# A change to a kernel

A Trainium2 kernel in Tile. Each change is traced through the code before it is run; then its result is given, and at the end why.

## The inputs

From the reference program:

~~~python
D_MODEL = 1024
BATCH = 1
SEQ = 1024
DEPTH = 1
DEC_BATCH = 8
DEC_SEQ = 1
PAST_LEN = 8192
PAGE_SIZE = 128
N_HEADS = 8
HEAD_DIM_K = 128
HEAD_DIM_V = 128
QK_DIM = N_HEADS * HEAD_DIM_K
V_DIM = N_HEADS * HEAD_DIM_V
QKV_DIM = 2 * QK_DIM + V_DIM
SHORT_CONV = 4
CHUNK = 64
CONF_DIM = D_MODEL // 2
CONF_CONV = 31
D_FF = 2816
FFN_CONV = 3
IN_COLS = QKV_DIM + V_DIM + 2 * N_HEADS + 2 * CONF_DIM + 2 * D_MODEL
NORM_EPS = 1e-6
kernel_name = "hybrid_gated_deltanet_conformer_convffn_step"
_first_inputs = setup_inputs
_narrow_inputs = setup_inputs
~~~

The reference program's inputs, by name, type and shape:

~~~text
x_prompt: float32 [1, 1024, 1024]
x_sample: float32 [8, 1, 1024]
state_delta: float32 [1, 8, 8, 128, 128]
state_qkv_conv: float32 [1, 8, 3, 3072]
state_conf_conv: float32 [1, 8, 30, 512]
state_ffn_conv: float32 [1, 8, 2, 5632]
norm_mix_w: float32 [1, 1024]
w_in: float32 [1, 1024, 7184]
conv_qkv_w: float32 [1, 4, 3072]
a_log: float32 [1, 8]
dt_bias: float32 [1, 8]
delta_norm_w: float32 [1, 128]
w_o_delta: float32 [1, 1024, 1024]
conf_conv_w: float32 [1, 31, 512]
conf_conv_b: float32 [1, 512]
conf_ln_w: float32 [1, 512]
conf_ln_b: float32 [1, 512]
w_o_conf: float32 [1, 512, 1024]
w_out: float32 [1, 1024, 1024]
norm_ffn_w: float32 [1, 1024]
w_up: float32 [1, 1024, 5632]
ffn_conv_w: float32 [1, 3, 5632]
ffn_conv_b: float32 [1, 5632]
w_down: float32 [1, 2816, 1024]
norm_final_w: float32 [1024]
~~~

## The kernel

This version passes the check below. Parts that the changes do not touch are left out, as marked.

~~~python
from contextlib import ExitStack
import numpy as np
import concourse.bass as bass
import concourse.tile as tile
from concourse import mybir
F32 = mybir.dt.float32
F32R = mybir.dt.float32r
I32 = mybir.dt.int32
AF = mybir.ActivationFunctionType
ALU = mybir.AluOpType
PSUM = bass.MemoryType.PSUM
DRAM = bass.MemoryType.DRAM
P = 128
D = 1024
KT = D // P
T = 1024
NB = 8
NT = T + NB
TH = 344
NTH = 3
NH = 8
NC = T // P
HB = 32
CONF = 512
CI = CONF // P
CW = 31
SC = 4
FF = 2816
NF = FF // P
FW = 3
EPS = 1e-6
MAGIC = 1597463007.0
# ... lines 33 to 37 left out
C_MEAN = C_X0 + 256
C_N = C_MEAN + 128
# ... lines 40 to 42 left out
C_ALL = C_SUF + 128
IN_SHAPES = dict(
# ... lines 45 to 47 left out
    const=(P, C_ALL), cqw=(P, NH, 3, SC), ccw=(P, CI, CW), ccv=(P, 3, CI), cfw=(P, 2 * NF, FW), cfb=(P, 2 * NF),
    nrm=(P, 3, KT), dnw=(P, 1), bab=(16, 1), alog=(1, NH),
# ... lines 50 to 55 left out
def body(tc, I, O):
    nc = tc.nc
    top = ExitStack()
    R = dict(reuse_waits="tile")
    def mul(out, a, b):
        nc.vector.tensor_tensor(out=out, in0=a, in1=b, op=ALU.mult)
    def add(out, a, b):
        nc.vector.tensor_tensor(out=out, in0=a, in1=b, op=ALU.add)
    def sub(out, a, b):
        nc.vector.tensor_tensor(out=out, in0=a, in1=b, op=ALU.subtract)
    def stt(out, a, s, b, op0, op1):
        nc.vector.scalar_tensor_tensor(out=out, in0=a, scalar=s, in1=b, op0=op0, op1=op1)
    def split(hi, lo, x):
        nc.scalar.copy(hi, x)
        sub(lo, x, hi.bitcast(F32))
    with top:
        top.enter_context(tc.manual_schedule(engines={mybir.EngineType.PE}))
        dram = top.enter_context(tc.tile_pool(name="dram", bufs=1, space=DRAM))
        cp = top.enter_context(tc.tile_pool(name="const", bufs=1, side="left", **R))
        wp = top.enter_context(tc.tile_pool(name="wp", bufs=2, side="left", **R))
        ap = top.enter_context(tc.tile_pool(name="act", bufs=1, side="left", **R))
        mmp = top.enter_context(tc.tile_pool(name="mmp", bufs=2, space=PSUM, **R))
        const = cp.tile([P, C_N], F32, name="const")
        ident = const[:, C_ID:C_ID + P]
        ones = cp.tile([P, P], F32, name="ones")
        nc.vector.memset(ones, 1.0)
        M1 = const[:, C_M1:C_M1 + P]
        M2 = const[:, C_M2:C_M2 + P]
        X0c = const[:, C_X0:C_X0 + 256]
        meanm = const[:, C_MEAN:C_MEAN + P]
        nrm = cp.tile([P, 3, KT], F32, name="nrm")
        th = [(t * TH, TH, TH if t < 2 else T - 2 * TH) for t in range(NTH)]
        def rsqrt(out, x, pool, shape, iters=3):
            t = pool.tile(shape, F32, tag="rs_t", name="rs_t")
            nc.vector.tensor_scalar(out=out.bitcast(I32), in0=x.bitcast(I32), scalar1=-0.5, scalar2=MAGIC,
                                    op0=ALU.mult, op1=ALU.add)
            for _ in range(iters):
# ... lines 93 to 113 stand in the diff
                wlist += [I["wga"][h - 1], I["wga"][h]]
            else:
                wlist += [I["wb"][h // 2], I["wa"][h // 2]]
            if h > 0:
                wlist.append(I["wz"][h - 1])
            wlist += [I["wk"][h], I["wq"][h], I["wv"][h]]
        wlist.append(I["wz"][NH - 1])
# ... lines 121 to 126 stand in the diff
            lo = pool.tile([P, kt, P], F32R, tag=ltag, name="wlo", bufs=bufs)
# ... lines 128 to 138 stand in the diff
                wstate["ready"].append(load_w(wlist[wstate["i"]], wp))
                wstate["i"] += 1
            return wstate["ready"].pop(0)
        bg = []
        def tick():
            for job in list(bg):
                if job["wait"] > 1:
                    job["wait"] -= 1
                    continue
                try:
                    job["wait"] = int(2 * (next(job["gen"]) or 1))
# ... lines 150 to 157 stand in the diff
            while not job["done"]:
                tick()
        def gemm(ps, w, rhs, kt, sel=None):
            wh, wl = w
            rh, rl = rhs
            parts = ((wh, rh), (wl, rh), (wh, rl))
# ... lines 164 to 170 stand in the diff
                                 stop=k == kt - 1 and i == 2)
                if n % 4 == 3:
                    tick()
        def mmtile():
            return mmp.tile([P, TH], F32, tag="mm", name="mm")
        cst = ExitStack()
        cf = cst.enter_context(tc.tile_pool(name="conf", bufs=1, side="left", **R))
        hhi = [ap.tile([P, KT, TH], F32R, tag=f"ahi{t}", name=f"hhi{t}") for t in range(NTH)]
# ... lines 179 to 197 stand in the diff
                nc.tensor.matmul(rb[:, o:o + n], r[0:n, j:j + 1].to_broadcast([n, P]), ident[0:n, 0:n],
                                 start=True, stop=True)
            return rb[:, 0:w]
        cqw = cp.tile([P, NH, 3, SC], F32, name="cqw")
        ccw = cp.tile([P, CI, CW], F32, name="ccw")
        ccv = cp.tile([P, 3, CI], F32, name="ccv")
        dnw = cp.tile([P, 1], F32, name="dnw")
        bab = cp.tile([16, 1], F32, name="bab")
        alog = cp.tile([P, NH], F32, name="alog")
        d_gc = dram.tile([2, NH * NC, P], F32, name="d_gc")
        d_dec = dram.tile([2, NB, NH], F32, name="d_dec")
        d_og = dram.tile([2, NH, P, T], F32, name="d_og")
        d_c = dram.tile([CI, P, T], F32, name="d_c")
        d_ga = dram.tile([KT, P, NT], F32, name="d_ga")
        d_gb = dram.tile([KT, P, NT], F32, name="d_gb")
        d_ch = dram.tile([2, CI, P, NT], F32, name="d_ch")
# ... lines 214 to 222 left out
        sgp = hs.enter_context(tc.tile_pool(name="sgp", bufs=4, side="right", **R))
        hstk = ExitStack()
        flags = dict()
        Xs = []
        hp = hstk.enter_context(tc.tile_pool(name="hp", bufs=1, side="right", **R))
        pst = hs.enter_context(tc.tile_pool(name="pst", bufs=3, space=PSUM, **R))
        psc = hs.enter_context(tc.tile_pool(name="psc", bufs=1, space=PSUM, **R))
        qpo = hp.tile([P, 24, SC - 1], F32, name="qpo")
        cpo = cf.tile([P, CI, CW - 1], F32, name="cpo")
        tt = hp.tile([P, NC, P], F32, name="tt")
# ... lines 233 to 239 stand in the diff
                ((hp, "zT", 2), (hp, "zT", 2), (hp, "pt", 2), (hp, "kt", 1))
# ... lines 241 to 329 stand in the diff
            cum = hp.tile([P, 3, P], F32, tag="kt", name="cum")
            nc.sync.dma_start(cum.rearrange("p a b -> p (a b)"), I["const"][:, C_TRI:C_ALL])
            tri, mid, suf = cum[:, 0], cum[:, 1], cum[:, 2]
            def carve(*sh):
                n = int(np.prod(sh))
# ... lines 335 to 337 left out
            btp = trp()
            btv = btp[:, 0:144].rearrange("p (c e) -> p c e", e=16)
            for c in range(NC):
                nc.tensor.transpose(btv[:, c, :], bas[:, c * P:(c + 1) * P], ident[0:16, 0:16])
            nc.tensor.transpose(btv[0:NB, NC, :], bas[:, T:NT], ident[0:16, 0:16])
            yield 2
            bt = carve(NC + 1, 16)
            nc.vector.memset(bt[:, NC, :], 0.0)
            nc.vector.tensor_copy(bt[:, 0:NC, :], btv[:, 0:NC, :])
            nc.vector.tensor_copy(bt[0:NB, NC, :], btv[0:NB, NC, :])
# ... lines 348 to 354 stand in the diff
            nc.scalar.activation(e, ab, AF.Exp, scale=-1.0)
            nc.vector.tensor_scalar(out=s, in0=e, scalar1=2.0, scalar2=None, op0=ALU.add)
            nc.vector.reciprocal(out=s2, in_=s)
            mul(s, e, s2)
            mul(s2, s, s)
            nc.vector.tensor_scalar(out=pl, in0=s2, scalar1=1.0 / 17, scalar2=None, op0=ALU.mult)
            for d in (15, 13, 11, 9, 7, 5, 3):
                stt(pl, pl, 1.0 / d, s2, ALU.add, ALU.mult)
            stt(pl, pl, 1.0, s, ALU.add, ALU.mult)
            nc.vector.tensor_scalar(out=e, in0=al, scalar1=0.0, scalar2=None, op0=ALU.max)
            stt(pl, pl, 2.0, e, ALU.mult, ALU.add)
            stt(g, pl, -1.0, ng.unsqueeze(1).to_broadcast(sh), ALU.mult, ALU.mult)
# ... lines 367 to 378 left out
            for i, src in enumerate((gcc, gam)):
                rp = trp()
                nc.tensor.transpose(rp[0:NG, 0:P], src.rearrange("p h c -> p (h c)"), ident)
                gr = carve(P)[0:NG]
# ... lines 383 to 392 left out
        def qkv_tile(h, j, dst, sq):
            w = cqw[:, h, j, :]
            raws = []
            def ev(t, ps, t0, n, npr):
                raw = hp.tile([P, SC - 1 + TH], F32, tag="raw", name="raw", bufs=2)
# ... lines 398 to 408 left out
                for i in (2, 1, 0):
                    stt(d, raw[:, i:i + npr], w[:, i:i + 1], d, ALU.mult, ALU.add)
                nc.scalar.activation(d, d, AF.Silu)
            tiles3([(next_w(), ev)])
        def z_tile(h, dst):
            def ev(t, ps, t0, n, npr):
                nc.scalar.activation(dst[:, t0:t0 + npr], ps[:, 0:npr], AF.Silu)
                if t == 2:
                    nc.scalar.activation(zdec[:, h, :], ps[:, npr:n], AF.Silu)
            tiles3([(next_w(), ev)])
        def glu_tiles(i):
            u = cf.tile([P, CW - 1 + T], F32, tag="u", name="u")
            stc = cf.tile([P, NB, CW], F32, tag="stc", name="stc")
# ... lines 422 to 438 stand in the diff
            nc.sync.dma_start(O["cs"][i], stc)
            acc = cf.tile([P, T], F32, tag="cacc", name="cacc")
            nc.scalar.activation(acc, u[:, CW - 1:CW - 1 + T], AF.Identity, bias=ccv[:, 0, i:i + 1],
                                 scale=ccw[:, i, CW - 1:CW])
            for j in range(CW - 1):
                for o in (0, 512):
                    stt(acc[:, o:o + 512], u[:, j + o:j + o + 512], ccw[:, i, j:j + 1], acc[:, o:o + 512], ALU.mult, ALU.add)
                    yield 1 + (j % 3 == 0)
            nc.sync.dma_start(d_c[i], acc)
            mul(stc, stc, ccw[:, i, :].unsqueeze(1).to_broadcast([P, NB, CW]))
            nc.vector.tensor_reduce(out=cdec[:, i, :], in_=stc, op=ALU.add, axis=mybir.AxisListType.X)
            nc.vector.tensor_scalar(out=cdec[:, i, :], in0=cdec[:, i, :], scalar1=ccv[:, 0, i:i + 1], scalar2=None,
                                    op0=ALU.add)
        CP = NT // 4
        def conf_norm():
            for q in range(4):
                t0 = q * CP
                c = cf.tile([P, CI, CP], F32, tag="u", name="c")
                scr = cf.tile([P, 3, CP], F32, tag="cacc", name="cscr")
                s, acc, sq = scr[:, 0], scr[:, 1], scr[:, 2]
                npr = min(CP, T - t0)
# ... lines 460 to 474 left out
                rb = yield from col_rsqrt_g(cf, trp, trp, acc, CP, 1.0 / CONF)
                for i in range(CI):
                    stt(c[:, i, :], c[:, i, :], ccv[:, 1, i:i + 1], rb, ALU.mult, ALU.mult)
                    nc.scalar.activation(c[:, i, :], c[:, i, :], AF.Silu, bias=ccv[:, 2, i:i + 1])
                    oh = cf.tile([P, CP], F32R, tag="stc" if i % 2 else "coh", name="chh")
                    ol = cf.tile([P, CP], F32R, tag="sb" if i % 2 else "col", name="cll")
                    split(oh, ol, c[:, i, :])
                    for x, v in enumerate((oh, ol)):
                        nc.sync.dma_start(d_ch[x, i, :, t0:t0 + CP], v.bitcast(F32))
                    yield
# ... lines 485 to 491 stand in the diff
            tiles3([(next_w(), gate_ev(dst))])
        cs = [slice(c * P, (c + 1) * P) for c in range(NC)]
        def sumsq(src, ss):
            for half in range(2):
                g = trp()
                gv = g.rearrange("p (c i) -> p c i", i=P)
                for i in range(4):
                    nc.tensor.transpose(gv[:, i, :], src[:, cs[half * 4 + i]], ident)
# ... lines 500 to 504 left out
        def delta_a(X):
            h, kT = X["h"], X["kT"]
# ... lines 507 to 512 left out
            sc = hp.tile([P, 4, NC], F32, tag="sc", name="sc", bufs=2)
            brk, c1, nc1g, rqs = [sc[:, i, :] for i in range(4)]
# ... lines 515 to 519 left out
            while h > 0 and "qdone" not in Xs[h - 1]:
# ... lines 521 to 523 left out
            gr = hp.tile([P, NC, P], F32, tag="gr", name="gr")
            nc.sync.dma_start(gr.rearrange("p c i -> p (c i)"),
                              d_gc[0, h * NC:(h + 1) * NC].rearrange("c i -> (c i)").unsqueeze(0).broadcast_to([P, T]))
            yield 2
            while h > 0 and "dt" not in Xs[h - 1]:
                yield
            am = hp.tile([P, NC, P], F32, tag="am", name="am")
# ... lines 531 to 540 stand in the diff
                gv = g.rearrange("p (c i) -> p c i", i=P)
                for i in range(4):
                    c = half * 4 + i
                    nc.tensor.matmul(gv[:, i, :], kT[:, cs[c]], kT[:, cs[c]], start=True, stop=True)
                for i in range(4):
                    c = half * 4 + i
                    stt(am[:, c, :], gv[:, i, :], c1[:, c:c + 1], am[:, c, :], ALU.mult, ALU.mult)
                yield
            for b in range(4):
                nc.sync.dma_start(d_a[b].rearrange("c i j -> i c j"),
                                  am[HB * b:HB * (b + 1), :, HB * b:HB * (b + 1)])
# ... lines 552 to 572 left out
                nc.sync.dma_start(dt[HB * b:HB * (b + 1)].rearrange("p c r -> p (c r)"),
                                  d_x[:, b].rearrange("i c r -> i (c r)"))
            yield 14 if h == NH - 1 else 22 if h == 0 else 18
            X.update(dt=dt, d_x=d_x)
        def delta_q(X):
# ... lines 578 to 592 stand in the diff
            yield 3
            for half in range(2):
                g = trp()
                gv = g.rearrange("p (c i) -> p c i", i=P)
                for i in range(4):
                    c = half * 4 + i
                    nc.tensor.matmul(gv[:, i, :], kT[:, cs[c]], qT[:, cs[c]], start=True, stop=True)
                mul(pt[:, 4 * half:4 * half + 4, :], gv, pt[:, 4 * half:4 * half + 4, :])
                yield
            ss = hp.tile([P, NC], F32, tag="ss", name="ss")
            yield from sumsq(qT, ss)
            nc.vector.tensor_scalar(out=ss, in0=ss, scalar1=EPS, scalar2=None, op0=ALU.add)
# ... lines 605 to 611 stand in the diff
                yield
            am, pt = X["am"], X["pt"]
            brk, c1, nc1g, rqs = X["sc"]
            kt = hp.tile([P, NC, P], F32, tag="kt", name="kt")
            vs = hp.tile([P, NC, P], F32, tag="vs", name="vs")
            for src, dst, scl in ((vT, vs, brk), (kT, kt, eg[:, h, :])):
                for half in range(2):
                    g = trp()
                    gv = g.rearrange("p (c i) -> p c i", i=P)
                    for i in range(4):
                        nc.tensor.transpose(gv[:, i, :], src[:, cs[half * 4 + i]], ident)
# ... lines 623 to 635 left out
            zs = hp.tile([P, NC, HB], F32, tag="zs", name="zs")
            xs = hp.tile([P, NC, HB], F32, tag="xs", name="xs")
            ev, odd = (slice(0, 32), slice(64, 96)), (slice(32, 64), slice(96, 128))
# ... lines 639 to 663 left out
            t1 = hp.tile([64, NC, 64], F32, tag="zs", name="t1")
            z2 = hp.tile([64, NC, 64], F32, tag="xs", name="z2")
# ... lines 666 to 682 left out
            for c in range(NC):
                if c > 0:
                    pk = psc.tile([P, P], F32, tag="ch", name="pk")
# ... lines 686 to 714 left out
        def delta_c(X):
# ... lines 716 to 719 left out
            x = hp.tile([P, NC], F32, tag="fx", name="fx")
# ... lines 721 to 733 left out
            for qr in range(4):
# ... lines 735 to 739 left out
                og = oo[:, 2 * qr:2 * qr + 2, :].rearrange("p c i -> p (c i)")
# ... lines 741 to 807 left out
        def decode_end():
            X = Xs[NH - 1]
# ... lines 810 to 814 left out
            ps3 = trp()
# ... lines 816 to 824 left out
        def og_load():
            slots = (("Sb", "vb"), ("zT", "kT"), ("qT", "pt"), ("gr", "ab"), ("am", "vT"), ("kt", "vs"), ("tt", "kT"),
                     ("qT", "pt"))
            X, W = Xs[NH - 1], Xs[NH - 2]
            ready = (lambda: "dec" in X, lambda: "done" in W and "zT" in X, lambda: "chained" in W,
                     lambda: "qdone" in X and "dt" in X, lambda: "merged" in X) + (lambda: "chained" in X,) * 3
            for h in range(NH):
                while not ready[h]():
                    yield
                for i, og in enumerate((oghi, oglo)):
# ... lines 835 to 841 stand in the diff
                split(oghi[h][:, T:NT], oglo[h][:, T:NT], ogd[:, h, :])
            flags["og"] = True
        jb = []
        def chain_b():
            for h in range(NH):
                while len(Xs) <= h:
                    yield
                yield from delta_b(Xs[h])
# ... lines 850 to 862 stand in the diff
            if h % 2:
                gate(d_ga[h - 1])
                gate(d_ga[h])
            else:
                if conv:
                    finish(conv)
                u, stc = glu_tiles(h // 2)
                conv = spawn(conf_conv(h // 2, u, stc))
            if h == 0:
                spawn(chain_b())
            if h > 0:
                wait_x(h - 3, "done")
# ... lines 875 to 880 left out
            kT = hp.tile([P, T], F32, tag="kT", name="kT", bufs=2)
            qkv_tile(h, 1, kT, sq_)
            X = dict(h=h, kT=kT)
            ja = spawn(delta_a(X))
            qT = hp.tile([P, T], F32, tag="qT", name="qT", bufs=2)
# ... lines 886 to 896 left out
        wait_x(NH - 3, "done")
# ... lines 898 to 902 left out
        def conf_tail():
            while not conv["done"]:
                yield
            yield from conf_norm()
        cj = spawn(conf_tail())
        for m in range(KT):
            gate(d_gb[m])
        while not ("og" in flags and "done" in Xs[NH - 1]):
            tick()
        mhi = [ap.tile([P, KT, TH], F32R, tag=f"ahi{t}", name=f"mhi{t}") for t in range(NTH)]
        mlo = [ap.tile([P, KT, TH], F32R, tag=f"alo{t}", name=f"mlo{t}") for t in range(NTH)]
        c0st = ExitStack()
        chi, clo = [None] * NTH, [None] * NTH
        def load_c0():
# ... lines 917 to 923 stand in the diff
                v[t] = [og[k][:, 0:TH] for k in range(CI * (t - 1), CI * t)]
                for k in range(CI):
                    (nc.sync if t == 1 else nc.sync).dma_start(v[t][k].bitcast(F32), d_ch[i, k, :, t * TH:(t + 1) * TH])
        for m in range(KT):
            w = next_w()
            for t, (t0, n, npr) in enumerate(th):
                sa = sgp.tile([P, TH], F32, tag="sg", name="sga")
# ... lines 931 to 938 stand in the diff
            if m == KT - 2:
                finish(cj)
                cst.close()
                load_c0()
        sas = (("raw", 2), ("zs", 1), ("raw", 2), ("xs", 1))
        for m in range(KT):
            w = next_w()
            for t, (t0, n, npr) in enumerate(th):
                sg = sgp.tile([P, TH], F32, tag="sg", name="sgb")
                nc.sync.dma_start(sg, d_gb[m, :, t0:t0 + TH])
                g, bufs = sas[(NTH * m + t) % 4]
                sa = hp.tile([P, TH], F32, tag=g, name="sa", bufs=bufs)
# ... lines 951 to 959 stand in the diff
        fst = ExitStack()
        rp_ = fst.enter_context(tc.tile_pool(name="res", bufs=1, side="right", **R))
        x1 = [rp_.tile([P, KT, TH], F32, name=f"x1_{t}") for t in range(NTH)]
        nsp = fst.enter_context(tc.tile_pool(name="nsp", bufs=1, side="right", **R))
        mm2 = fst.enter_context(tc.tile_pool(name="mm2", bufs=4, space=PSUM, **R))
        psn2 = fst.enter_context(tc.tile_pool(name="psn2", bufs=1, space=PSUM, **R))
        alt = dict(i=0)
# ... lines 967 to 974 left out
        def sq_acc(t, src, m, key):
# ... lines 976 to 978 left out
            else:
                sq = nsp.tile([P, TH], F32, tag="nsq", name="nsq", bufs=2)
# ... lines 981 to 983 left out
        op_ = ost.enter_context(tc.tile_pool(name="op", bufs=2, side="right", **R))
        wo = [None] * KT
        h2hi, h2lo = [None] * NTH, [None] * NTH
        def norm2(t):
            yield 3
            rb = yield from col_rsqrt_g(nsp, psc_, psb_, nacc[t], TH, 1.0 / D)
# ... lines 990 to 999 left out
        for t, (t0, n, npr) in enumerate(th):
            for m in range(KT):
                if t == 0 and m + 1 < KT:
                    load_wo(m + 1)
                xs = op_.tile([P, TH], F32, tag="xs", name="xs")
# ... lines 1005 to 1028 left out
        def up_mm(i, raw, acc):
            nc.gpsimd.memset(raw[:, 0:FW - 1], 0.0)
            def ev(t, ps, t0, n, npr):
                nc.scalar.copy(raw[:, FW - 1 + t0:FW - 1 + t0 + npr], ps[:, 0:npr])
                nc.scalar.activation(acc[:, t0:t0 + npr], ps[:, 0:npr], AF.Identity, bias=cfb[:, i:i + 1],
                                     scale=cfw[:, i, 2:3])
# ... lines 1035 to 1037 left out
        def up_taps(i, raw, acc, lo=0, hi=T):
# ... lines 1039 to 1082 left out
        def up_last(f):
# ... lines 1084 to 1086 left out
            def act(t):
                lo, hi, end = t * TH, min((t + 1) * TH, T), (t + 1) * TH
# ... lines 1089 to 1093 left out
            for t in range(NTH):
# ... lines 1095 to 1098 left out
                if t == 0:
                    wh = ap.tile([P, 2, KT, P], F32R, tag="ahi0", name="wdh")
                    wl = ap.tile([P, 2, KT, P], F32R, tag="alo0", name="wdl")
                    for i in range(2):
                        wd[f - 1 + i] = split_w(I["wdn"][f - 1 + i], wh[:, i], wl[:, i])
                elif t == 1:
                    yh[f] = ap.tile([P, NT], F32R, tag="ahi1", name="yh")
                    yl[f] = ap.tile([P, NT], F32R, tag="alo1", name="yl")
                    act(0)
                    act(1)
                else:
                    act(2)
# ... lines 1111 to 1117 stand in the diff
            for f in fs:
                whm, wlm = wd[f][0][:, m, :], wd[f][1][:, m, :]
# ... lines 1120 to 1125 stand in the diff
            up_pair(G * g)
            up_pair(G * g + 1)
            if g > 0:
                for m in range(KT):
                    for t in range(NTH):
                        down_mt((G * g - 2, G * g - 1), m, t)
            get_wd(g)
        up_pair(NF - 2)
        up_last(NF - 1)
        nc.sync.dma_start(O["fp"], fpo)
        nc.sync.dma_start(O["fs"], stf)
        def final(t):
            t0, n, _ = th[t]
            yield 1
            rb = yield from col_rsqrt_g(nsp, psc_, psb_, nacc[t], TH, 1.0 / D, 2)
# ... lines 1141 to 1151 stand in the diff
def _const():
    c = np.zeros((P, C_ALL), np.float32)
    i = np.arange(P)
    c[:, C_ID:C_ID + P] = np.eye(P)
# ... lines 1156 to 1158 left out
    x0 = np.zeros((P, HB, 8), np.float32)
    for p in range(P):
        for s in range(8):
            x0[p, 4 * s + p // HB, s] = 1.0
# ... lines 1163 to 1168 left out
def _layout(a):
# ... lines 1170 to 1183 left out
    d = dict(
# ... lines 1185 to 1189 left out
        const=_const(),
# ... lines 1191 to 1193 left out
        nrm=np.stack([chan(a["norm_mix_w"][0]), chan(a["norm_ffn_w"][0]), chan(a["norm_final_w"])], 1),
        dnw=a["delta_norm_w"][0][:, None],
        bab=np.concatenate([np.zeros(8, np.float32), a["dt_bias"][0]])[:, None], alog=a["a_log"],
# ... lines 1197 to 1205 left out
def _unlayout(r):
# ... lines 1207 to 1216 left out
    qs = r["qs"].transpose(1, 2, 0, 3, 4).reshape(P, 24, NB, SC)
# ... lines 1218 to 1227 left out
def kernel(**inputs):
# ... lines 1229 to 1232 left out
    ins = {k: nc.dram_tensor("in_" + k, a.shape, F32, kind="ExternalInput").ap() for k, a in arrays.items()}
# ... lines 1234 to 1238 left out
~~~

## The check

Each version is built for the chip and then run in the instruction-level simulator with its race detector on. The run must end, and the outputs must be finite and agree with the reference within bounds. A version can fail by a data race, a semaphore race, a deadlock, NaN or inf, wrong values, a read of memory that it has not written, or a refusal by the build. The simulator fills memory that was never written with NaN and refuses most reads of bytes that still belong to an earlier tile. Tile gives a tile its slot at its first write; tiles of one tag take their slots in the order in which the code first writes them, while other ready work may be reordered; a deadlock over slots is found when the kernel is built.

## Change 1, to the kernel above

~~~diff
--- before.py
+++ after.py
@@ -93,21 +93,6 @@
                 mul(t, out, out)
                 stt(t, t, -0.5, x, ALU.mult, ALU.mult)
                 stt(out, t, 1.5, out, ALU.add, ALU.mult)
-        def wide_rsqrt(ps, scale, r, x, t):
-            halves = (slice(0, TH // 2), slice(TH // 2, TH))
-            for v in halves:
-                nc.vector.tensor_scalar(out=x[:, v], in0=ps[:, v], scalar1=scale, scalar2=EPS, op0=ALU.mult,
-                                        op1=ALU.add)
-            for v in halves:
-                nc.vector.tensor_scalar(out=r[:, v].bitcast(I32), in0=x[:, v].bitcast(I32), scalar1=-0.5,
-                                        scalar2=MAGIC, op0=ALU.mult, op1=ALU.add)
-            for _ in range(3):
-                for v in halves:
-                    mul(t[:, v], r[:, v], r[:, v])
-                for v in halves:
-                    stt(t[:, v], t[:, v], -0.5, x[:, v], ALU.mult, ALU.mult)
-                for v in halves:
-                    stt(r[:, v], t[:, v], 1.5, r[:, v], ALU.add, ALU.mult)
         wlist = [I["wba"]]
         for h in range(NH):
             if h % 2:
@@ -121,6 +106,7 @@
         for src in ("wgb", "wod", "woc"):
             wlist += [I[src][m] for m in range(KT)]
         wstate = dict(i=0, ready=[], n=len(wlist))
+        weng = dict(e=nc.gpsimd)
         def load_w(src, pool, htag="whi", ltag="wlo", bufs=3):
             kt = src.shape[1]
             hi = pool.tile([P, kt, P], F32R, tag=htag, name="whi", bufs=bufs)
@@ -128,11 +114,11 @@
             return split_w(src, hi, lo)
         def split_w(src, hi, lo):
             kt = src.shape[1]
-            with ExitStack():
-                for k in range(0, kt, 4):
-                    raw = wp.tile([P, 4, P], F32, tag="wraw", name="wraw")
-                    nc.sync.dma_start(raw, src[:, k:k + 4, :])
-                    split(hi[:, k:k + 4], lo[:, k:k + 4], raw)
+            for k in range(0, kt, 4):
+                raw = wp.tile([P, 4, P], F32, tag="wraw", name="wraw")
+                nc.sync.dma_start(raw, src[:, k:k + 4, :])
+                nc.scalar.copy(hi[:, k:k + 4], raw)
+                weng["e"].tensor_tensor(out=lo[:, k:k + 4], in0=raw, in1=hi[:, k:k + 4].bitcast(F32), op=ALU.subtract)
             return hi, lo
         def next_w():
             while wstate["i"] < wstate["n"] and len(wstate["ready"]) < 3:
@@ -150,8 +136,8 @@
                 except StopIteration:
                     job["done"] = True
                     bg.remove(job)
-        def spawn(gen):
-            job = dict(gen=gen, wait=1, done=False)
+        def spawn(gen, wait=1):
+            job = dict(gen=gen, wait=wait, done=False)
             bg.append(job)
             return job
         def finish(job):
@@ -164,7 +150,7 @@
             if sel is None:
                 seq = [(k, i) for k in range(kt) for i in range(3)]
             else:
-                seq = [(k, i) for i in sel for k in range(kt)]
+                seq = [(k, i) for k in range(kt) for i in sel]
             for n, (k, i) in enumerate(seq):
                 lhs, r = parts[i]
                 nc.tensor.matmul(ps, lhs[:, k, :], r(k), start=k == 0 and i == 0,
@@ -179,19 +165,23 @@
         hlo = [ap.tile([P, KT, TH], F32R, tag=f"alo{t}", name=f"hlo{t}") for t in range(NTH)]
         def hrhs(t):
             return (lambda k: hhi[t][:, k, :]), (lambda k: hlo[t][:, k, :])
-        def col_rsqrt_g(pool, ps1, ps2, acc, w, scale, wait=4):
+        def col_rsqrt_g(pool, ps1, ps2, acc, w, scale, wait=4, urgent=False):
             nj = -(-w // P)
             cols = [(j, j * P, min(P, w - j * P)) for j in range(nj)]
             ps = ps1()
-            r = pool.tile([P, nj], F32, tag="nrm_r", name="nrm_r")
-            x = pool.tile([P, nj], F32, tag="nrm_x", name="nrm_x")
+            r = pool.tile([P, nj], F32, tag="nrm_r", name="nrm_r", bufs=2)
+            x = pool.tile([P, nj], F32, tag="nrm_x", name="nrm_x", bufs=2)
             nc.vector.memset(x, 1.0)
+            parts = acc if isinstance(acc, list) else [acc]
             for j, o, n in cols:
-                nc.tensor.matmul(ps[0:n, j:j + 1], acc[:, o:o + n], ones[:, 0:1], start=True, stop=True)
-            for j, o, n in cols:
-                nc.vector.tensor_scalar(out=x[0:n, j:j + 1], in0=ps[0:n, j:j + 1], scalar1=scale, scalar2=EPS,
-                                        op0=ALU.mult, op1=ALU.add)
-            rsqrt(r, x, pool, [P, nj])
+                for i, a in enumerate(parts):
+                    nc.tensor.matmul(ps[0:n, j:j + 1], a[:, o:o + n], ones[:, 0:1], start=i == 0,
+                                     stop=i == len(parts) - 1)
+            with tc.high_priority() if urgent else ExitStack():
+                for j, o, n in cols:
+                    nc.vector.tensor_scalar(out=x[0:n, j:j + 1], in0=ps[0:n, j:j + 1], scalar1=scale, scalar2=EPS,
+                                            op0=ALU.mult, op1=ALU.add)
+                rsqrt(r, x, pool, [P, nj])
             yield wait
             rb = ps2()
             for j, o, n in cols:
@@ -233,7 +223,7 @@
         nc.gpsimd.memset(tt, 0.0)
         def trp():
             return pst.tile([P, 512], F32, tag="tr", name="tr")
-        def load_x(t):
+        def load_x(t, between={}):
             t0 = t * TH
             slots = ((hp, "vs", 1), (hp, "am", 1), (hp, "vb", 1), (hp, "oo", 1)), \
                 ((hp, "vT", 1), (hp, "ab", 1), (hp, "gr", 1), (hp, "Sb", 1)), \
@@ -241,89 +231,140 @@
             xs_ = [p.tile([P, 2, TH], F32, tag=g, name="xt", bufs=b) for p, g, b in slots[t]]
             for k in range(0, KT, 2):
                 nc.sync.dma_start(xs_[k // 2], I["xT"][k:k + 2, :, t0:t0 + TH].rearrange("k p t -> p k t"))
+                if k in between:
+                    between[k]()
             return [xs_[k // 2][:, k % 2, :] for k in range(KT)]
-        def apply1(t, xk, rb):
+        def apply1(t, xk, rb, pk=()):
             for k in range(KT):
                 stt(xk[k], xk[k], nrm[:, 0, k:k + 1], rb, ALU.mult, ALU.mult)
                 nc.scalar.copy(hhi[t][:, k, :], xk[k])
             for k in range(KT):
-                sub(hlo[t][:, k, :], xk[k], hhi[t][:, k, :].bitcast(F32))
-        def sq_sum(xk):
-            acc = hp.tile([P, TH], F32, tag="kT", name="acc", bufs=2)
+                ins = (nc.gpsimd if k in pk else nc.vector).tensor_tensor(
+                    out=hlo[t][:, k, :], in0=xk[k], in1=hhi[t][:, k, :].bitcast(F32), op=ALU.subtract)
+            return ins
+        last = {}
+        def norm1(t, xk, acc, wait):
+            if wait:
+                yield wait
+            rb = yield from col_rsqrt_g(hp, trp, trp, acc, TH, 1.0 / D, 4, True)
+            last[t] = apply1(t, xk, rb, () if t == 1 else (2, 4, 6))
+        w0, w1, w2 = [[wp.tile([P, KT, P], F32R, tag=g, name=g, bufs=3) for g in ("whi", "wlo")] for _ in range(3)]
+        raw0 = [wp.tile([P, 4, P], F32, tag="wraw", name="wraw") for _ in range(2)]
+        raw1 = cf.tile([P, KT, P], F32, tag="cacc", name="raw1")
+        raw2 = hp.tile([P, KT, P], F32, tag="kT", name="raw2", bufs=2)
+        acc1, acc2 = [hp.tile([P, 2, TH], F32, tag="kT", name="accs", bufs=2)[:, i, :] for i in range(2)]
+        acc0 = hp.tile([P, TH], F32, tag="xs", name="acc0")
+        sqt = [hp.tile([P, TH], F32, tag="raw", name="sq", bufs=2) for _ in range(2)]
+        qs = [hp.tile([P, 2, TH], F32, tag="qT", name="sq", bufs=2) for _ in range(2)]
+        sqt += [qs[0][:, 0, :], qs[0][:, 1, :], qs[1][:, 0, :]]
+        acc1b = qs[1][:, 1, :]
+        def raw_load(i):
+            return lambda: nc.sync.dma_start(raw0[i], wlist[0][:, 4 * i:4 * i + 4, :])
+        def sq_add(acc, x, first, eng=nc.gpsimd):
+            if first:
+                nc.scalar.activation(acc, x, AF.Square)
+                return
+            sq = sqt.pop(0)
+            sqt.append(sq)
+            nc.scalar.activation(sq, x, AF.Square)
+            eng.tensor_tensor(out=acc, in0=acc, in1=sq, op=ALU.add)
+        def split_h(w, raw, i):
+            split(w[0][:, 4 * i:4 * i + 4], w[1][:, 4 * i:4 * i + 4], raw)
+        with tc.manual_schedule(engines={mybir.EngineType.DVE, mybir.EngineType.Activation}):
+            dmy = hp.tile([P, 1], F32, tag="fx", name="dmy")
+            nc.scalar.activation(dmy, ones[:, 0:1], AF.Silu)
+            nc.scalar.dma_start(nrm, I["nrm"])
+            x0 = load_x(0, {0: raw_load(0), 4: raw_load(1)})
+            nc.sync.dma_start(raw1, wlist[1])
+            x1_ = load_x(1)
+            nc.sync.dma_start(raw2, wlist[2])
+            nc.sync.dma_start(const, I["const"][:, 0:C_N])
+            x2_ = load_x(2)
             for k in range(KT):
-                if k == 0:
-                    nc.scalar.activation(acc, xk[k], AF.Square)
-                else:
-                    sq = hp.tile([P, TH], F32, tag="qT", name="sq", bufs=2)
-                    nc.scalar.activation(sq, xk[k], AF.Square)
-                    nc.gpsimd.tensor_tensor(out=acc, in0=acc, in1=sq, op=ALU.add)
-            return acc
-        def norm1(t, xk, acc, wait):
-            yield wait
-            rb = yield from col_rsqrt_g(hp, trp, trp, acc, TH, 1.0 / D)
-            apply1(t, xk, rb)
-        with tc.manual_schedule(engines={mybir.EngineType.DVE, mybir.EngineType.Activation}):
-            x0 = load_x(0)
-            raw0 = [wp.tile([P, 4, P], F32, tag="wraw", name="wraw") for _ in range(2)]
+                nc.scalar.activation(hhi[0][:, k, :], x0[k], AF.Copy, scale=nrm[:, 0, k:k + 1])
+                stt(hlo[0][:, k, :], x0[k], nrm[:, 0, k:k + 1], hhi[0][:, k, :].bitcast(F32), ALU.mult, ALU.subtract)
+                if k in (1, 5):
+                    split_h(w0, raw0[k // 4], k // 4)
+                if k % 2:
+                    sq_add(acc0, x0[k - 1], k == 1)
+                    sq_add(acc0, x0[k], False)
             for i in range(2):
-                nc.sync.dma_start(raw0[i], wlist[0][:, 4 * i:4 * i + 4, :])
-            nc.sync.dma_start(nrm, I["nrm"])
-            nc.sync.dma_start(const, I["const"][:, 0:C_N])
-            x1_, x2_ = load_x(1), load_x(2)
-            sp0 = trp()[:, 0:TH]
-            for k in range(0, KT, 2):
-                s0 = hp.tile([P, TH], F32, tag="qT", name="s0", bufs=2)
-                s1 = hp.tile([P, TH], F32, tag="raw", name="s1", bufs=2)
-                nc.scalar.activation(s0, x0[k], AF.Square)
-                mul(s1, x0[k + 1], x0[k + 1])
-                add(s0, s0, s1)
-                nc.tensor.matmul(sp0, ones, s0, start=k == 0, stop=k == KT - 2)
-            w0 = [wp.tile([P, KT, P], F32R, tag=g, name=g, bufs=3) for g in ("whi", "wlo")]
+                split_h(w1, raw1[:, 4 * i:4 * i + 4], i)
+            for k in range(4):
+                sq_add(acc1, x1_[k], k == 0)
+                sq_add(acc1b, x1_[4 + k], k == 0, nc.vector)
             for i in range(2):
-                split(w0[0][:, 4 * i:4 * i + 4], w0[1][:, 4 * i:4 * i + 4], raw0[i])
-            wstate["ready"].append(w0)
-            wstate["i"] = 1
-            acc1 = sq_sum(x1_)
-            rb0 = hp.tile([P, TH], F32, tag="zs", name="rb0")
-            wide_rsqrt(sp0, 1.0 / D, rb0, hp.tile([P, TH], F32, tag="xs", name="rs0"),
-                       hp.tile([P, TH], F32, tag="raw", name="rs0", bufs=2))
-            for k in range(KT):
-                stt(x0[k], x0[k], nrm[:, 0, k:k + 1], rb0, ALU.mult, ALU.mult)
-                nc.scalar.copy(hhi[0][:, k, :], x0[k])
-            wstate["ready"].append(load_w(wlist[1], wp))
-            wstate["i"] = 2
-            for k in range(KT):
-                sub(hlo[0][:, k, :], x0[k], hhi[0][:, k, :].bitcast(F32))
-            acc2 = sq_sum(x2_)
+                nc.scalar.copy(w2[0][:, 4 * i:4 * i + 4], raw2[:, 4 * i:4 * i + 4])
+                nc.gpsimd.tensor_tensor(out=w2[1][:, 4 * i:4 * i + 4], in0=raw2[:, 4 * i:4 * i + 4],
+                                        in1=w2[0][:, 4 * i:4 * i + 4].bitcast(F32), op=ALU.subtract)
+            wstate["ready"] += [w0, w1, w2]
+            wstate["i"] = 3
         for tl, nm in ((bab, "bab"), (cqw, "cqw"), (ccw, "ccw"), (ccv, "ccv"), (dnw, "dnw")):
-            nc.gpsimd.dma_start(tl, I[nm])
-        nc.gpsimd.dma_start(alog, I["alog"].broadcast_to([P, NH]))
-        nj = [spawn(norm1(1, x1_, acc1, 1)), spawn(norm1(2, x2_, acc2, 8))]
+            nc.sync.dma_start(tl, I[nm])
+        nc.sync.dma_start(alog, I["alog"].broadcast_to([P, NH]))
         NG = NH * NC
         bcol = hp.tile([P, NH, NC], F32, name="bcol")
         gcc = hp.tile([P, NH, NC], F32, name="gcc")
         gam = hp.tile([P, NH, NC], F32, name="gam")
         eg = hp.tile([P, NH, NC], F32, name="eg")
         gl = hp.tile([P, NH, NC], F32, name="gl")
-        def tiles3(todo, hook=None):
+        def tiles3(todo):
             for t in range(NTH):
-                if hook:
-                    hook(t)
-                for i, (w, ev) in enumerate(todo):
-                    if w is None:
-                        todo[i] = (next_w(), ev)
-                        w = todo[i][0]
-                    if hook and t == 0 and i < 2:
-                        ps = (mmtile(), ps) if i else mmtile()
-                        gemm(ps[0] if i else ps, w, hrhs(t), KT, (0, 1))
-                        if i:
-                            for j in range(2):
-                                gemm(ps[1 - j], todo[j][0], hrhs(t), KT, (2,))
-                                todo[j][1](t, ps[1 - j], *th[t])
-                        continue
+                for w, ev in todo:
                     ps = mmtile()
                     gemm(ps, w, hrhs(t), KT)
                     ev(t, ps, *th[t])
+        def first_tiles(evs):
+            rb0 = hp.tile([P, TH], F32, tag="zs", name="rb0")
+            ws = []
+            nj = {}
+            def norm0():
+                rb = yield from col_rsqrt_g(hp, trp, trp, acc0, TH, 1.0 / D, 4, True)
+                nc.scalar.copy(rb0, rb)
+            def renorm0():
+                yield 6
+                with tc.issue_after(last[2].ins):
+                    apply1(0, x0, rb0, (2, 4, 6))
+            for t in range(NTH):
+                if t:
+                    finish(nj[t])
+                ps = []
+                for i in range(2):
+                    if t == 0:
+                        ws.append(next_w())
+                    ps.append(mmtile())
+                    gemm(ps[i], ws[i], hrhs(t), KT, (0, 1))
+                if t == 0:
+                    n0 = norm0()
+                    next(n0)
+                for i in range(2):
+                    gemm(ps[i], ws[i], hrhs(t), KT, (2,))
+                if t:
+                    for i in range(2):
+                        evs[i](t, ps[i], *th[t])
+                    ps3 = mmtile()
+                else:
+                    for k in range(KT):
+                        sq_add(acc2, x2_[k], k == 0)
+                    n1 = norm1(1, x1_, [acc1, acc1b], 0)
+                    next(n1)
+                    nj[1] = spawn(n1, 5)
+                    ws.append(next_w())
+                    ps3 = trp()[:, 0:TH]
+                if t == 0:
+                    for _ in n0:
+                        pass
+                    for i in range(2):
+                        evs[i](t, ps[i], *th[t], rb0)
+                gemm(ps3, ws[2], hrhs(t), KT)
+                if t == 0:
+                    nj[2] = spawn(norm1(2, x2_, acc2, 2))
+                evs[2](t, ps3, *th[t], rb0 if t == 0 else None)
+                if t == 1:
+                    finish(nj[2])
+                    nj[0] = spawn(renorm0())
+            finish(nj[0])
+            weng["e"] = nc.vector
         def beta_alpha(bas):
             scr = hp.tile([P, T], F32, tag="vs", name="scr")
             used = dict(n=0)
@@ -348,7 +389,8 @@
             sh = [P, NC + 1, NH]
             be, ab, e, s, s2, pl, g = [carve(NC + 1, NH) for _ in range(7)]
             ng = carve(NH)
-            nc.scalar.activation(be, bt[:, :, 0:NH], AF.Sigmoid)
+            nc.scalar.activation(be, bt[:, :, 0:NH], AF.Tanh, scale=0.5)
+            nc.vector.tensor_scalar(out=be, in0=be, scalar1=0.5, scalar2=0.5, op0=ALU.mult, op1=ALU.add)
             al = bt[:, :, NH:16]
             nc.scalar.activation(ng, alog, AF.Exp)
             stt(ab, al, -1.0, al, ALU.mult, ALU.max)
@@ -422,17 +464,26 @@
             nc.sync.dma_start(stc, I["sconf"][i])
             nc.gpsimd.memset(u[:, 0:CW - 1], 0.0)
             sbs = {}
-            def ev_b(t, ps, t0, n, npr):
+            def ev_b(t, ps, t0, n, npr, rb=None):
                 sbs[t] = cf.tile([P, TH], F32, tag="sb", name="sb")
-                nc.scalar.activation(sbs[t], ps, AF.Sigmoid)
-            def ev_a(t, ps, t0, n, npr):
+                if rb is not None:
+                    mul(sbs[t], ps, rb)
+                    ps = sbs[t]
+                nc.scalar.activation(sbs[t], ps, AF.Tanh, scale=0.5)
+                if rb is None:
+                    nc.gpsimd.tensor_scalar(out=sbs[t], in0=sbs[t], scalar1=0.5, scalar2=0.5, op0=ALU.mult, op1=ALU.add)
+            def ev_a(t, ps, t0, n, npr, rb=None):
+                if rb is not None:
+                    stt(sbs[t], sbs[t], 1.0, rb, ALU.add, ALU.mult)
+                    stt(u[:, CW - 1 + t0:CW - 1 + t0 + npr], ps[:, 0:npr], 0.5, sbs[t][:, 0:npr], ALU.mult, ALU.mult)
+                    return
                 mul(u[:, CW - 1 + t0:CW - 1 + t0 + npr], ps[:, 0:npr], sbs[t][:, 0:npr])
                 if t == 2:
                     mul(stc[:, :, CW - 1], ps[:, npr:n], sbs[t][:, npr:n])
             if i:
                 tiles3([(next_w(), ev_b), (next_w(), ev_a)])
             else:
-                tiles3([(None, ev_ba), (None, ev_b), (None, ev_a)], norm_hook)
+                first_tiles((ev_ba, ev_b, ev_a))
             nc.gpsimd.tensor_copy(cpo[:, i, :], u[:, T:T + CW - 1])
             return u, stc
         def conf_conv(i, u, stc):
@@ -485,7 +536,7 @@
         def gate_ev(dst):
             def ev(t, ps, t0, n, npr):
                 sg = sgp.tile([P, TH], F32, tag="sg", name="sg")
-                nc.scalar.activation(sg, ps, AF.Sigmoid)
+                nc.scalar.activation(sg, ps, AF.Tanh, scale=0.5)
                 nc.scalar.dma_start(dst[:, t0:t0 + n], sg)
             return ev
         def gate(dst):
@@ -531,10 +582,17 @@
             for c in range(NC):
                 stt(am[:, c, :], gr[:, c, :], gcc[:, h, c:c + 1], M1, ALU.subtract, ALU.max)
                 if c % 2:
-                    yield
-            for v in (am[:, 0:4], am[:, 4:8]):
-                nc.scalar.activation(v, v, AF.Exp, scale=-1.0)
-            X.update(gr=gr, am=am, sc=(brk, c1, nc1g, rqs))
+                    yield 0.5
+            pt = hp.tile([P, NC, P], F32, tag="pt", name="pt", bufs=2)
+            for c in range(NC):
+                stt(pt[:, c, :], gr[:, c, :], gcc[:, h, c:c + 1], M2, ALU.subtract, ALU.min)
+                if c % 2:
+                    yield 0.5
+            amf, ptf = (d.rearrange("p c i -> p (c i)") for d in (am, pt))
+            first = nc.scalar.activation(amf, amf, AF.Exp, scale=-1.0)
+            with tc.issue_after(first.ins):
+                nc.scalar.activation(ptf, ptf, AF.Exp)
+            X.update(gr=gr, am=am, pt=pt, sc=(brk, c1, nc1g, rqs))
             yield 4
             for half in range(2):
                 g = trp()
@@ -578,15 +636,8 @@
             h, kT, qT = X["h"], X["kT"], X["qT"]
             while "gr" not in X:
                 yield
-            gr = X["gr"]
+            pt = X["pt"]
             brk, c1, nc1g, rqs = X["sc"]
-            pt = hp.tile([P, NC, P], F32, tag="pt", name="pt", bufs=2)
-            for c in range(NC):
-                stt(pt[:, c, :], gr[:, c, :], gcc[:, h, c:c + 1], M2, ALU.subtract, ALU.min)
-                if c % 2:
-                    yield
-            for v in (pt[:, 0:4], pt[:, 4:8]):
-                nc.scalar.activation(v, v, AF.Exp)
             gr2 = hp.tile([P, NC, P], F32, tag="gr", name="gr2")
             nc.sync.dma_start(gr2.rearrange("p c i -> p (c i)"),
                               d_gc[1, h * NC:(h + 1) * NC].rearrange("c i -> (c i)").unsqueeze(0).broadcast_to([P, T]))
@@ -605,7 +656,7 @@
             rsqrt(rqs, ss, hp, [P, NC])
             nc.vector.tensor_scalar(out=rqs, in0=rqs, scalar1=QS, scalar2=None, op0=ALU.mult)
             mul(qT, qT, gr2.rearrange("p c i -> p (c i)"))
-            X.update(pt=pt, qdone=True)
+            X.update(qdone=True)
         def delta_b(X):
             h, kT, qT, vT = X["h"], X["kT"], X["qT"], X["vT"]
             while "qdone" not in X:
@@ -835,7 +886,7 @@
                     g = slots[h][i]
                     og[h] = hp.tile([P, NT], F32R, tag=g, name="og", bufs=2 if g in ("zT", "kT", "qT", "pt") else 1)
                     if h < NH - 1:
-                        nc.gpsimd.dma_start(og[h][:, 0:T].bitcast(F32), d_og[i, h])
+                        nc.sync.dma_start(og[h][:, 0:T].bitcast(F32), d_og[i, h])
             while "ogd" not in flags:
                 yield
             for h in range(NH):
@@ -850,13 +901,14 @@
         def wait_x(h, key):
             while h >= 0 and key not in Xs[h]:
                 tick()
-        def norm_hook(t):
-            if t > 0:
-                finish(nj[t - 1])
         conv = None
         bas = hp.tile([16, NT], F32, tag="pt", name="bas", bufs=2)
-        def ev_ba(t, ps, t0, n, npr):
-            nc.scalar.activation(bas[:, t0:t0 + n], ps[0:16, :], AF.Identity, bias=bab)
+        def ev_ba(t, ps, t0, n, npr, rb=None):
+            d, src = bas[:, t0:t0 + n], ps[0:16, :]
+            if rb is not None:
+                mul(d, src, rb[0:16])
+                src = d
+            nc.scalar.activation(d, src, AF.Identity, bias=bab)
             if t == NTH - 1:
                 jb.append(spawn(beta_alpha(bas)))
         for h in range(NH):
@@ -917,7 +969,7 @@
             pool = c0st.enter_context(tc.tile_pool(name="c0", bufs=1, side="left", **R))
             for i, (v, nm) in enumerate(((chi, "chi"), (clo, "clo"))):
                 ct = pool.tile([P, CI, TH], F32R, name=nm)
-                nc.gpsimd.dma_start(ct.bitcast(F32), d_ch[i, :, :, 0:TH].rearrange("i p t -> p i t"))
+                nc.sync.dma_start(ct.bitcast(F32), d_ch[i, :, :, 0:TH].rearrange("i p t -> p i t"))
                 v[0] = [ct[:, k, :] for k in range(CI)]
         def load_c(t):
             for i, (v, og) in enumerate(((chi, oghi), (clo, oglo))):
@@ -931,8 +983,8 @@
                 nc.sync.dma_start(sa, d_ga[m, :, t0:t0 + n])
                 ps = mmtile()
                 gemm(ps, w, ((lambda k: oghi[k][:, t0:t0 + TH]), (lambda k: oglo[k][:, t0:t0 + TH])), KT)
-                mul(sa, ps, sa)
-                nc.gpsimd.dma_start(d_ga[m, :, t0:t0 + n], sa)
+                stt(sa, sa, 1.0, ps, ALU.add, ALU.mult)
+                nc.sync.dma_start(d_ga[m, :, t0:t0 + n], sa)
                 if m == KT - 1 and t == 0:
                     load_c(1)
                     load_c(2)
@@ -951,9 +1003,10 @@
                 nc.sync.dma_start(sa, d_ga[m, :, t0:t0 + TH])
                 ps = mmtile()
                 gemm(ps, w, ((lambda k: chi[t][k]), (lambda k: clo[t][k])), CI)
-                mul(sg, ps, sg)
+                stt(sg, sg, 1.0, ps, ALU.add, ALU.mult)
                 add(sg, sg, sa)
-                split(mhi[t][:, m, :], mlo[t][:, m, :], sg)
+                nc.scalar.activation(mhi[t][:, m, :], sg, AF.Copy, scale=0.5)
+                stt(mlo[t][:, m, :], sg, 0.5, mhi[t][:, m, :].bitcast(F32), ALU.mult, ALU.subtract)
         hstk.close()
         c0st.close()
         hs.close()
@@ -1111,7 +1164,7 @@
         def get_wd(g):
             for f in range(G * g, G * g + G):
                 wd[f] = load_w(I["wdn"][f], fp_, "wdh", "wdl", 2)
-        def down_mt(fs, m, t):
+        def down_mt(fs, m, t, hook=None):
             t0 = t * TH
             ps = mmtile2()
             n, last = 0, 3 * len(fs) - 1
@@ -1120,6 +1173,8 @@
                 for w, y in ((whm, yh), (whm, yl), (wlm, yh)):
                     nc.tensor.matmul(ps, w, y[f][:, t0:t0 + TH], start=n == 0, stop=n == last)
                     n += 1
+                if hook and f == fs[1]:
+                    hook()
             add(x1[t][:, m, :], x1[t][:, m, :], ps)
         NGR = NF // G
         for g in range(NGR - 1):
@@ -1141,11 +1196,15 @@
             for m in range(KT):
                 stt(x1[t][:, m, :], x1[t][:, m, :], nrm[:, 2, m:m + 1], rb, ALU.mult, ALU.mult)
                 nc.sync.dma_start(O["y"][m, :, t0:t0 + n], x1[t][:, m, :])
+                if t < 2:
+                    yield 0.5
         for t, (t0, n, npr) in enumerate(th):
             for m in range(KT):
                 tick()
-                down_mt(range(NF - 4, NF), m, t)
+                down_mt(range(NF - 4, NF), m, t, tick)
                 sq_acc(t, x1[t][:, m, :], m, "nf")
+            if t:
+                finish(fj)
             fj = spawn(final(t))
         finish(fj)
         fst.close()
~~~

### Trace

1. Inventory in diff order.
 - `wide_rsqrt` goes.
 - `weng` picks the engine for weight low halves.
 - `spawn` gains `wait`.
 - `gemm` with `sel` is now k-major.
 - `col_rsqrt_g` takes a list of partial sums; `nrm_r`/`nrm_x` get two buffers; optional high priority.
 - `load_x(between)`; `apply1(pk)` returns an instruction.
 - The start block writes unnormalised `hhi[0]`/`hlo[0]`, splits w0..w2, and puts squares in tags kT, xs, raw, qT.
 - `first_tiles` replaces the hook.
 - Sigmoid becomes Tanh for beta, GLU and gates.
 - `pt` moves from `delta_q` to `delta_a`.
 - Some gpsimd DMAs move to sync.
 - `down_mt` gets a hook; `final` yields.

2. Values of tile 0. `hhi[0]` holds F32R(nrm·x), and `stt(... ALU.mult, ALU.subtract)` leaves nrm·x − hi. x0 is not overwritten. The column scale 1/rms commutes with the matmul, so scaling the output by rb0 is right. `ev_ba` multiplies by `rb[0:16]`, then adds the bias. `ev_b` makes tanh(ps·rb/2); `ev_a` makes (tanh+1)·rb, then 0.5·ps times that, which is a·sigmoid(b). For t=1,2, gpsimd turns tanh into sigmoid in SBUF before `mul`. All three agree with the old formula.

3. Gates. d_ga and d_gb now hold tanh. `stt(sa, sa, 1.0, ps, ALU.add, ALU.mult)` gives twice the gated value, and so does sg. Their sum is halved by `AF.Copy, scale=0.5`, and `mlo` is 0.5·sg − hi. The factor 2 is removed once, on both halves.

4. Accumulation flags. With `sel=(0,1)` the first matmul is k=0,i=0: start. With `(2,)` only k=7,i=2 has stop. ps[0] and ps[1] are separate mmp banks, and norm matmuls between them go to a trp bank. In `col_rsqrt_g` each column j runs all its parts before j+1 starts. Could column 1's start spoil column 0? It clears bits, not data, as the Trainium skill's PSUM page says, and column 0 is already complete.

5. PSUM slots at t=0, by first write: n0 ps (tr slot 1), n1 ps (2), n0 rb (3), ps3 (slot 1, after DVE read n0 ps), n1 rb (slot 2 or 3). `ps3 = trp()` is called before n0 resumes but written after. The PE order is fixed: is anything waited on that PE issues later? ps3 needs n0's tensor_scalar; n0's rb needs rsqrt on DVE; n1's rb needs acc1/acc1b, which depend on no matmul. Norm 2's ps comes in a tick after `evs[2](0)` has been emitted. No cycle.

6. Start-block slots. kT has two: raw2, tileA (acc1), then tileB (acc2) takes raw2's slot after the w2 copy and subtract. The comprehension makes two tiles, used at offsets 0 and TH, both inside [P,2,TH]. qT: qs[0], qs[1]; acc1b is half 1 of qs[1], squares use half 0, so they are disjoint. raw: two. The five square buffers rotate, a reuse waiting for its add. raw1 is 4 KiB in cacc, as the later acc. dmy is one element in fx. Manual Activation and DVE order contains no read of anything PE writes.

7. w0..w2 fill the three whi/wlo slots. The second `next_w()` emits load_w(wlist[3]), whose whi waits for w0, used through t=2. Does that wait block the evictions at t=0? The manual block for Activation has ended, so other ready work may go ahead; gpsimd is never manual. The gemms do not read wlist[3]. It clears.

8. Lifetime of x0, in tags vs, am, vb, oo. `beta_alpha` takes vs for `scr`. Is renorm0 traced before it? renorm0 is spawned at the end of t=1. Ticks in t=2: 4+4 from sel (0,1), 2+2 from (2,), total 12. Tick 1 sets wait to 12; ticks 2 to 12 bring it to 1; tick 13 runs `apply1(0...)`. beta_alpha is spawned by `evs[0]` after tick 12, stands behind it in `bg`, and tick 13 is in gemm(ps3). So x0 is read first. `last[2]` exists because `finish(nj[2])` precedes the spawn; its k=7 subtract is on vector. `hhi[0]` is rewritten only after all three tile-0 gemms; they are in PE order ahead, and Tile tracks the write after read.

9. norm1(1): `next(n1)` with wait 0 goes to `yield 4`; spawn with 5 gives four decrements, then rb and apply1 within ps3's six ticks. `finish(nj[1])` guards t=1. `nj[2]` is finished at the end of t=1. Each hhi has its writer traced before its reader.

10. `pt` in `delta_a`. Slots: x2's tile, bas, then pt(0) in x2's slot after apply1(2). For pt(h) the slot comes from pt(h-2). Could an early request stop PE? Its writers are DVE and Activation, neither manual here; delta_a's matmuls depend on am, not pt. The consumer that frees PSUM is still delta_q's `mul(pt...)`, in its old place. gr is read by pt before gr2 takes the tag. `first` precedes the pt Exp by issue order only, which needs no data. `yield 0.5` gives int(1.0)=1. The rest of delta_b's pt reads is left out.

11. Operand legality. gpsimd subtracts touch SBUF only; F32R output with `bitcast(F32)` inputs matches what vector did. Activation Copy with a `[P,1]` scale: the activation page gives Copy (id 128 or 129) special operand handling, without forbidding a pointer scale. `stt` with one PSUM input (ps or rb) and one SBUF input respects the one-PSUM-input rule. `tc.high_priority()` is not described in what is printed; whether it exists cannot be settled here.

12. Tail. Norm matmuls go into psn2 banks, not down_mt's bank; mm2 and psn2 are separate pools. `finish(fj)` before the next spawn keeps one rb in use; fj exists from t=0. Space growth: two small double buffers per pool. DMAs moved to sync carry the same shapes without casts; Tile waits on completion.

13. Weighing: no step yields a certain fault. The riskiest access is the late reread of x0 through the vs tag, closed by `nj[0] = spawn(renorm0())` running at tick 13 ahead of beta_alpha. Remaining doubt is the builder's view of Copy with a pointer scale and slot cycles in left-out lines. The version should pass.

Verdict before the run: it passes the check (chance of passing: 77 in 100).

### Result

The version passed the check.

## Why change 1 passed

A near version produced NaN or inf:

~~~text
output 0 (1, 1024, 1024): relative error nan (under 2e-2 is asked for); farthest at (0, 344, 640): nan for -26.781999588012695; 132096 of 1048576 elements are not finite
output 1 (8, 1, 1024): relative error 2.203e-06 (under 2e-2 is asked for); farthest at (3, 0, 290): 24.651325225830078 for 24.650894165039062
output 2 (1, 1, 8, 128, 128): relative error 6.918e-06 (under 2e-2 is asked for); farthest at (0, 0, 4, 125, 29): 2.6690311431884766 for 2.6690943241119385
output 3 (1, 1, 3, 3072): relative error 3.241e-07 (under 2e-2 is asked for); farthest at (0, 0, 0, 1346): -3.744964361190796 for -3.7449707984924316
[cut]
~~~

From that version to this one (the hunks that bear on the fault; 3 others are left out):

~~~diff
--- before.py
+++ after.py
@@ -1165,5 +1165,5 @@
             for f in range(G * g, G * g + G):
                 wd[f] = load_w(I["wdn"][f], fp_, "wdh", "wdl", 2)
-        def down_mt(fs, m, t):
+        def down_mt(fs, m, t, hook=None):
             t0 = t * TH
             ps = mmtile2()
@@ -1174,4 +1174,6 @@
                     nc.tensor.matmul(ps, w, y[f][:, t0:t0 + TH], start=n == 0, stop=n == last)
                     n += 1
+                if hook and f == fs[1]:
+                    hook()
             add(x1[t][:, m, :], x1[t][:, m, :], ps)
         NGR = NF // G
@@ -1195,11 +1197,13 @@
                 stt(x1[t][:, m, :], x1[t][:, m, :], nrm[:, 2, m:m + 1], rb, ALU.mult, ALU.mult)
                 nc.sync.dma_start(O["y"][m, :, t0:t0 + n], x1[t][:, m, :])
-                if t < 2 and m % 1 == 0:
-                    yield 1
+                if t < 2:
+                    yield 0.5
         for t, (t0, n, npr) in enumerate(th):
             for m in range(KT):
                 tick()
-                down_mt(range(NF - 4, NF), m, t)
+                down_mt(range(NF - 4, NF), m, t, tick)
                 sq_acc(t, x1[t][:, m, :], m, "nf")
+            if t:
+                finish(fj)
             fj = spawn(final(t))
         finish(fj)
~~~

It could most easily have broken in `final(t)`: the new per-row yield spreads its stores over more ticks, and the last `finish(fj)` drains only the last job. A store still suspended then is never emitted.

In the near version `down_mt` has no hook, so each t gives 8 ticks, and `yield 1` costs two ticks per row. final(1), spawned after tick 8 (counting from t=1), emits row 0 at tick 15 and row 4 at tick 23. final(2) runs all its rows in tick 23, because `t < 2` is false there, and the loop in `finish` stops. Rows m=5, 6, 7 of t=1 are never stored.

The message matches: the element it names is at token 344, channel 640 = 5·128, and 132096 = 3·128·344 elements. NaN is the fill of memory never written.

Here `hook()` doubles the ticks to 16 per t and `yield 0.5` gives int(1.0)=1 tick per row. final(0) emits row 0 at its tick 7 and row 7 at tick 14, and ends at 15. `if t: finish(fj)` would drain it regardless. Both come from the code; the rule that a suspended generator emits nothing beyond the yield it stopped at is plain code. The DMAs moved to sync do not bear on the message.

On a chip. No chip run of this version is shown, and a pass in the simulator leaves that open.

The trace in hindsight. The forecast was right. No single step decided it; step 12 came nearest, but gave `finish(fj)` only the reason "keeps one rb in use". It never counted the ticks of `final`, so the risk of dropped stores was not seen. Step 10 is false in "delta_a's matmuls depend on am": they read `kT[:, cs[c]]` twice, and am enters only in the `stt` after them. Recounts in steps 8 (12 ticks, then the 13th) and 9 (run on the fifth of six ticks) hold. Step 12's bank claim rests on left-out lines for `psc_` and `psb_`. The pass settles, for the builder and simulator, the doubts over `tc.high_priority()`, Copy with a pointer scale, and slot cycles.

To carry over. When a yield is added to a generator that emits output stores, count ticks to its last store and check that every such job, not only the last spawned, is finished before the kernel ends.
